# A change to a kernel

A Trainium2 kernel in raw Bass. Each change is traced through the code before it is run; then its result is given, and at the end why.

## The inputs

From the reference program:

~~~python
D_MODEL = 1024
BATCH = 1
SEQ = 128
DEPTH = 2
DEC_BATCH = 1
DEC_SEQ = 256
PAST_LEN = 128
GRID_W = 64
EPS = 1e-6
ATT_HEADS = 8
ATT_KV_HEADS = 2
HEAD_DIM = 64
ATT_GROUP = ATT_HEADS // ATT_KV_HEADS
ATT_W = ATT_HEADS * HEAD_DIM
KV_W = ATT_KV_HEADS * HEAD_DIM
ATT_COLS = ATT_W + 2 * KV_W
WINDOW = 128
BLK = 128
ROPE_BASE = 10000.0
RW_HEADS = 4
RW_HD = 64
RW_W = RW_HEADS * RW_HD
RW_W_RANK = 32
RW_A_RANK = 32
RW_G_RANK = 64
RW_COLS = 3 * RW_W + RW_W_RANK + RW_A_RANK + RW_G_RANK
RW_DECAY_SCALE = 0.606531
RW_GN_EPS = 64e-5
SSD_HEADS = 4
SSD_HD = 64
SSD_W = SSD_HEADS * SSD_HD
SSD_GROUPS = 2
SSD_STATE = 64
SSD_CONV_K = 3
SSD_CONV_DIM = SSD_W + 2 * SSD_GROUPS * SSD_STATE
SSD_CHUNK = 128
SSD_COLS = SSD_W + SSD_CONV_DIM + SSD_HEADS
IN_COLS = ATT_COLS + RW_COLS + SSD_COLS
MIX_W = ATT_W + RW_W + SSD_W
N_EXPERTS = 16
N_GROUPS = 4
EXP_PER_GROUP = N_EXPERTS // N_GROUPS
TOP_K = 2
D_FF = 256
MOE_BLK = 128
kernel_name = 'hybrid_diffusion_prefix_trunk_step'
~~~

The reference program's inputs, by name, type and shape:

~~~text
x_prompt: float32 [1, 128, 1024]
x_sample: float32 [1, 256, 1024]
cache_k: float32 [1, 2, 128, 2, 64]
cache_v: float32 [1, 2, 128, 2, 64]
state_rwkv: float32 [1, 2, 2, 4, 64, 64]
state_ssd: float32 [1, 2, 2, 4, 64, 64]
c: float32 [1, 1024]
c_ctx: float32 [1024]
w_mod: float32 [2, 1024, 6144]
b_mod: float32 [2, 6144]
norm1_w: float32 [2, 1024]
norm2_w: float32 [2, 1024]
w_in: float32 [2, 1024, 2436]
w_out: float32 [2, 1024, 1024]
q_norm_w: float32 [2, 64]
k_norm_w: float32 [2, 64]
attn_sink: float32 [2, 8]
rw_mu: float32 [2, 2, 896]
rw_w0: float32 [2, 2, 256]
rw_w_up: float32 [2, 2, 32, 256]
rw_a0: float32 [2, 2, 256]
rw_a_up: float32 [2, 2, 32, 256]
rw_g_up: float32 [2, 64, 256]
rw_k_k: float32 [2, 256]
rw_k_a: float32 [2, 256]
rw_r_k: float32 [2, 4, 64]
rw_ln_w: float32 [2, 256]
rw_ln_b: float32 [2, 256]
ssd_conv_w: float32 [2, 3, 512]
ssd_conv_b: float32 [2, 512]
ssd_dt_bias: float32 [2, 2, 4]
ssd_a_log: float32 [2, 2, 4]
ssd_d: float32 [2, 4]
ssd_norm_w: float32 [2, 256]
router_w: float32 [1024, 16]
router_bias: float32 [16]
exp_gate: float32 [2, 16, 1024, 256]
exp_up: float32 [2, 16, 1024, 256]
exp_down: float32 [2, 16, 256, 1024]
~~~

## The kernel

This version passes the check below. Parts that the changes do not touch are left out, as marked.

~~~python
import concourse.bass as bass
from concourse import mybir
from contextlib import ExitStack
DEPTH = 2
P = 128
D = 1024
KT = D // P
TILES = 3
COL = [0, P + 1, 2 * P + 1]
W = 3 * P + 1
LAT = COL[1]
SEGMENTS = [(0, 0, P), (1, LAT, W)]
EPS = 1e-6
GN_EPS = 64e-5
DECAY = 0.606531
NEG = -1e30
UQ, UK, UV, UR, URK, URV, ULORA, UZ, UX, UB, UC, UDT = 0, 4, 5, 6, 8, 10, 12, 13, 15, 17, 18, 19
U_TILES = 20
DT_ROWS = 64
EXPERTS = 16
GROUPS = 4
EXPERT_ITEMS = 3
TOP_K = 2
SLOT = 96
BLOCKS = (TILES * P * TOP_K - EXPERTS) // SLOT + EXPERTS
ITEM = 2048
GATHERED = 2
MOD_ITEMS, IN_ITEMS, OUT_ITEMS = 24, 10, 4
DENSE_ITEMS = MOD_ITEMS + IN_ITEMS + OUT_ITEMS
LAYER_ITEMS = DENSE_ITEMS + EXPERTS * EXPERT_ITEMS
SLOTS = 5
MOD_CHUNKS = 12
MOD_PLACES = ["start", "norm1", "sc0", "pv0", "pv1", "pv2", "batches", "ssd", "ys", "norm2", "rows"]
MOD_AT = {(0, "start"): 2, (0, "norm1"): 2, (0, "sc0"): 1, (0, "pv0"): 1, (0, "pv1"): 1, (0, "pv2"): 1, (0, "batches"): 3,
# ... lines 35 to 37 left out
AFTER_U = {6: "qk_squares", 8: "v_columns", 13: "rotation"}
def modulation_schedule():
    queue = [(l, c) for l in range(DEPTH) for c in range(MOD_CHUNKS)]
    out = {}
    for l in range(DEPTH):
        for place in MOD_PLACES:
            n = MOD_AT.get((l, place), 0)
            out[l, place], queue = queue[:n], queue[n:]
    assert not queue
    return out
MOD_SCHEDULE = modulation_schedule()
def modulation_steps(l, place):
    chunks = MOD_SCHEDULE[l, place]
    for i, chunk in enumerate(chunks):
        yield ("mod", *chunk)
        if i:
            yield ("modT", *chunks[i - 1])
    if chunks:
        yield ("modT", *chunks[-1])
RW_BATCHES = [(0, 0), (0, 1), (1, 0), (2, 1), (2, 0), (1, 1)]
STATE_BATCHES = 4
RW_STEPS = ["matrices", "power1", "power2", "power3", "power4", "transpose", "cross0", "merge0", "cross1",
            "merge1", "cross2", "merge2", "rhs", "solve", "output", "factors", "state"]
RW_ORDER = [(step, b) for pair in ((0, 1), (2, 3), (4, 5)) for step in RW_STEPS for b in pair
            if b < STATE_BATCHES or step not in ("factors", "state")]
SSD_STATES = [(0, 0), (0, 1), (1, 0), (2, 1)]
ATT_STEPS = [("scores", 0), ("scores", 1), ("values", 0), ("scores", 2), ("values", 1), ("values", 2)]
def columns(names):
    at, out = 0, {}
    for name, n in names:
        out[name] = (at, at + n)
        at += n
    return out, at
LAYER_COLS, LAYER_N = columns([
# ... lines 72 to 75 left out
CONST_COLS, CONST_N = columns([
# ... lines 77 to 83 left out
    def g(consumer, *key):
        plan.append((key, consumer))
    def fill(l, place):
        for step in modulation_steps(l, place):
            g("a" if step[0] == "mod" else "v", *step)
# ... lines 89 to 219 left out
BLOCKS_OF = [(BLOCKS + 1) // 2, BLOCKS // 2]
def loads_before(l, b):
    assert GATHERED % 2 == 0
    return l * (BLOCKS_OF[b % 2] - GATHERED // 2) + (b - GATHERED) // 2
def program(nc, a):
    fp32 = mybir.dt.float32
    ALU = mybir.AluOpType
    ACT = mybir.ActivationFunctionType
    X = mybir.AxisListType.X
    ctx = ExitStack()
    with ctx:
        def sb(name, n):
            return ctx.enter_context(nc.sbuf_tensor("sb_" + name, [P, n], fp32))
        def sem(name):
            return ctx.enter_context(nc.semaphore(name))
        def shaped(ap, *dims):
            names = [f"d{i}" for i in range(len(dims))]
            sizes = {k: v for k, v in zip(names[1:], dims[1:])}
            return ap.rearrange(f"p ({' '.join(names)}) -> p {' '.join(names)}", **sizes)
        ring = sb("ring", SLOTS * ITEM)
        xT = shaped(sb("xT", KT * W)[:, :], KT, W)
        hT_flat = sb("hT", KT * W)[:, :]
        hT = shaped(hT_flat, KT, W)
        u_flat = sb("u", U_TILES * (W + 2))[:, :]
        u = shaped(u_flat, U_TILES, W + 2)
        sq_flat = sb("sq", KT * W)[:, :]
        sq = shaped(sq_flat, KT, W)
# ... lines 247 to 251 left out
        mod = shaped(sb("mod", 96)[:, :], 48, 2)
        scale1 = shaped(sb("scale1", 16)[:, :], 8, 2)
        scale2 = shaped(sb("scale2", 16)[:, :], 8, 2)
        tmp = sb("tmp", 2 * W)
        mod_rows = [sb(f"mod_rows{i}", 512) for i in range(2)]
        cols = sb("cols", 32)
        AREN = 13776
# ... lines 259 to 263 left out
        rows = ctx.enter_context(nc.sbuf_tensor("sb_rows", [P, 2 * TILES], mybir.dt.uint32))
        block_expert = ctx.enter_context(nc.sbuf_tensor("sb_block_expert", [P, BLOCKS + 1], mybir.dt.int32))
        x_slots = nc.dram_tensor("x_slots", (BLOCKS * SLOT, D), fp32, kind="Internal").ap()
        y_slots = nc.dram_tensor("y_slots", (BLOCKS * SLOT, D), fp32, kind="Internal").ap()
        banks = [ctx.enter_context(nc.psum_tensor(f"bank{i}", [P, 512], fp32)) for i in range(8)]
        def carve(base, *dims):
            n = 1
            for x in dims:
                n *= x
            assert base[1] + n <= base[2], (base, dims)
            ap = base[0][:, base[1]:base[1] + n]
            base[1] += n
            return shaped(ap, *dims) if len(dims) > 1 else ap
# ... lines 277 to 352 left out
        def C(name, rows=slice(0, P)):
            lo, hi = CONST_COLS[name]
            return consts[rows, lo:hi]
        def Lp(name, rows=slice(0, P)):
            lo, hi = LAYER_COLS[name]
            return small[rows, lo:hi]
        def Lc(name, i, rows=slice(0, P)):
            lo = LAYER_COLS[name][0]
            return small[rows, lo + i:lo + i + 1]
        def bc(ap, dim, n):
            ap = ap.unsqueeze(dim)
            shape = list(ap.shape)
            shape[dim] = n
            return ap.broadcast_to(shape)
# ... lines 367 to 374 left out
        psum_filled = sem("psum_filled")
# ... lines 376 to 378 left out
        def open_bank(pe, *key):
            n = index[key]
            assert n == opened[0], (key, plan[opened[0]])
            opened[0] += 1
            if n >= 8:
                old, consumer = plan[n - 8]
                pe.wait_ge(psum_read[consumer], read_no[old])
            return banks[n % 8]
        def filled(eng, *key):
            eng.wait_ge(psum_filled, index[key] + 1)
            return banks[index[key] % 8]
        def read(*key):
            consumer = plan[index[key]][1]
            released[consumer] += 1
            assert read_no[key] == released[consumer], key
            return psum_read[consumer]
        def taken(eng, *key):
            eng.wait_ge(psum_read[plan[index[key]][1]], read_no[key])
        def blocks_used(eng, l):
            eng.wait_ge(blocks_ready, l + 1)
            return eng.value_load(block_expert[0:1, BLOCKS:BLOCKS + 1], min_val=0, max_val=BLOCKS)
        def block_groups(l, b):
            return index["gate", l, b], index["down", l, b, 1] + 1
        def reads_before(consumer, n):
            return sum(c == consumer for _, c in plan[:n])
        def skip_reads(eng, consumer, l, b):
            first, end = block_groups(l, b)
            before = reads_before(consumer, first)
            eng.wait_ge(psum_read[consumer], before)
            eng.nop().then_inc(psum_read[consumer], reads_before(consumer, end) - before)
        item_ready = [sem(f"weights_ready{i}") for i in range(SLOTS)]
        consts_loaded = sem("consts_loaded")
        cond_loaded = sem("cond_loaded")
        x_loaded = sem("x_loaded")
        small_loaded = sem("small_loaded")
        out_written = sem("out_written")
        gaps_cleared = sem("gaps_cleared")
        cond_ready = sem("cond_ready")
        xsq_ready = sem("xsq_ready")
        h_ready = sem("h_ready")
        qk_sq_ready = sem("qk_sq_ready")
        qn_ready = sem("qn_ready")
        rope_ready = sem("rope_ready")
        shifted_ready = sem("shifted_ready")
        exps_ready = sem("exps_ready")
        probs_ready = sem("probs_ready")
        kv_copied = sem("kv_copied")
        mixed_ready = sem("mixed_ready")
        lora_ready = sem("lora_ready")
        kk_sq_ready = sem("kk_sq_ready")
        bonus_in_ready = sem("bonus_in_ready")
        decay_arg_ready = sem("decay_arg_ready")
        decay_exp_ready = sem("decay_exp_ready")
        factors_ready = sem("factors_ready")
        state_ready = sem("state_ready")
# ... lines 434 to 461 left out
        def wait_stored(eng, l, b):
            if b < EXPERTS:
                eng.wait_ge(y_written[b % 2], 16 * (l * (EXPERTS // 2) + b // 2 + 1))
            else:
                eng.wait_ge(more_y_written[l][b - EXPERTS], 16)
# ... lines 467 to 472 left out
        def _(sp):
# ... lines 474 to 502 left out
            for n, (where, _) in enumerate(stream):
# ... lines 504 to 506 left out
                if n == 4:
                    sp.dma_start(xT, shaped(a["x"][:, :], KT, W)).then_inc(x_loaded, 16)
                    sp.dma_start(small[:, :], a["small"][0]).then_inc(small_loaded, 16)
                if kind == "expert":
# ... lines 511 to 527 left out
        def _(pool):
            pool.wait_ge(zeros_set, 1)
            filled(pool, "ms", 0, 1)
            pool.dma_start(x_slots.rearrange("(b p) c -> p b c", p=SLOT),
                           bc(ye[0][0:SLOT, :], 1, BLOCKS)).then_inc(slots_cleared, 16)
            pool.dma_start(y_slots[EXPERTS * SLOT:, :].rearrange("(b p) c -> p b c", p=SLOT),
                           bc(ye[0][0:SLOT, :], 1, BLOCKS - EXPERTS)).then_inc(slots_cleared, 16)
            for l in range(DEPTH):
                pool.wait_ge(kv_copied, 2 * (l + 1))
# ... lines 537 to 545 left out
                for k in range(2):
                    for t in range(TILES):
                        c = k * TILES + t
                        pool.indirect_dma_start(x_slots, bass.IndirectOffsetOnAxis(rows[:, c:c + 1], 0),
                                                h_tm[:, t, :], None).then_inc(scattered, 16)
                used = blocks_used(pool, l)
                def store_block(b):
                    taken(pool, "down", l, b, 0)
                    taken(pool, "down", l, b, 1)
                    done = y_written[b % 2] if b < EXPERTS else more_y_written[l][b - EXPERTS]
                    pool.dma_start(y_slots[b * SLOT:(b + 1) * SLOT, :], ye[b % 2][0:SLOT, :]).then_inc(done, 16)
# ... lines 557 to 566 left out
                for t in range(TILES):
                    for k, y in enumerate((y1, y2)):
                        c = k * TILES + t
                        pool.indirect_dma_start(y[:, t, :], None, y_slots,
                                                bass.IndirectOffsetOnAxis(rows[:, c:c + 1], 0))\
                            .then_inc(y_gathered[t], 16)
            taken(pool, "yt", DEPTH - 1, TILES - 1, 1)
            pool.dma_start(shaped(a["y"][:, :], KT, W), xT).then_inc(out_written, 16)
            pool.wait_ge(out_written, 16 * (4 * DEPTH + 1))
        @block.tensor
        def _(pe):
            items = [0]
            def next_item():
                n = items[0]
                pe.wait_ge(item_ready[n % SLOTS], 16 * (n // SLOTS + 1))
                items[0] += 1
                return ring[:, (n % SLOTS) * ITEM:(n % SLOTS + 1) * ITEM]
            def mm(out, lhsT, rhs, start=True, stop=True):
                return nc.tensor.matmul(out, lhsT, rhs, start=start, stop=stop, skip_group_check=True)
            def tr(out, in_, n=P):
                return nc.tensor.transpose(out, in_, C("ident")[0:n, 0:n])
            def mean_square(l, which):
                bank = open_bank(pe, "ms", l, which)
                pe.wait_ge(xsq_ready, 2 * l + which)
                for k in range(KT):
                    last = mm(bank[:, 0:W], C("ones"), sq[:, k, :], k == 0, k == KT - 1)
                last.then_inc(psum_filled, 1)
                fill(l, f"norm{which}")
            def project(item, off, src, kts, out, m=P):
                for k in range(kts):
                    last = mm(out, item[:, off + k * m:off + (k + 1) * m], src[:, k, :], k == 0, k == kts - 1)
                return last
            def fill(l, place):
                cv = shaped(scond[:, :], KT, 2)
                for kind, ml, c in modulation_steps(l, place):
                    bank = open_bank(pe, kind, ml, c)
                    if kind == "mod":
                        if (ml, c) == (0, 0):
                            pe.wait_ge(cond_ready, 1)
                        for i in range(2):
                            item = shaped(next_item(), 4, 512)
                            for k in range(4):
                                last = mm(bank[0:2, :], cv[:, 4 * i + k, :], item[:, k, :], i + k == 0, i + k == 4)
                    else:
                        if (ml, c) == (0, 0):
                            pe.wait_ge(consts_loaded, 16)
                        taken(pe, "mod", ml, c)
                        for i in range(4):
                            last = tr(bank[:, 2 * i:2 * i + 2], mod_rows[c % 2][0:2, i * P:(i + 1) * P], 2)
                    last.then_inc(psum_filled, 1)
            def in_projection(l):
                pe.wait_ge(h_ready, 4 * l + 2)
                for c in range(U_TILES):
                    if c % 2 == 0:
                        item = next_item()
                    bank = open_bank(pe, "u", l, c)
                    m = DT_ROWS if c == UDT else P
                    project(item, (c % 2) * KT * P, hT, KT, bank[0:m, 0:W], m).then_inc(psum_filled, 1)
                    after_u(l, AFTER_U.get(c))
            def after_u(l, step):
                for i in range(5 if step == "qk_squares" else 0):
                    bank = open_bank(pe, "qkms", l, i)
                    pe.wait_ge(qk_sq_ready, l + 1)
                    mm(bank[:, 0:W], C("head"), sq[:, i, :]).then_inc(psum_filled, 1)
                if step == "v_columns":
                    bank = open_bank(pe, "vt", l)
                    taken(pe, "u", l, UV)
                    for t in range(TILES):
                        last = tr(bank[:, t * P:(t + 1) * P], u[:, UV, 1 + COL[t]:1 + COL[t] + P])
                    last.then_inc(psum_filled, 1)
                for i in range(5 if step == "rotation" else 0):
                    bank = open_bank(pe, "rope", l, i)
                    pe.wait_ge(qn_ready, 5 * l + i + 1)
                    mm(bank[:, 0:2 * P], C("rot"), qn[:, i, LAT:W]).then_inc(psum_filled, 1)
            def attention(l):
                def att_scores(t):
                    c0 = COL[t]
                    for h in range(8):
# ... lines 645 to 651 left out
                        else:
                            mm(bank[:, 0:2 * P], q, qn[p:p + 64, 4, LAT:W])
                            last = mm(bank[:, 2 * P:3 * P], q, Lp("kc", slice(p, p + 64)))
                        last.then_inc(psum_filled, 1)
# ... lines 656 to 686 left out
            def rwkv_inputs(l):
# ... lines 688 to 699 left out
                for i in range(2):
                    bank = open_bank(pe, "kkn", l, i)
                    pe.wait_ge(kk_sq_ready, l + 1)
                    mm(bank[:, 0:W], C("head"), sq[:, i, :]).then_inc(psum_filled, 1)
                for i in range(2):
                    bank = open_bank(pe, "bon", l, i)
                    pe.wait_ge(bonus_in_ready, l + 1)
                    mm(bank[:, 0:W], C("head"), sq[:, 2 + i, :]).then_inc(psum_filled, 1)
                for i in range(2):
                    bank = open_bank(pe, "rvt", l, i)
# ... lines 710 to 712 left out
            def four(bank, lhsT, rhs):
                for j in range(4):
                    last = mm(bank[:, j * P:(j + 1) * P], lhsT[:, j, :], rhs[:, j, :])
                last.then_inc(psum_filled, 1)
# ... lines 717 to 824 left out
            def rwkv_norm(l):
                for i in range(2):
                    bank = open_bank(pe, "gnm", l, i)
                    pe.wait_ge(gn_in_ready, l + 1)
                    mm(bank[:, 0:W], C("head"), y_rw[:, i, :]).then_inc(psum_filled, 1)
                for i in range(2):
                    bank = open_bank(pe, "gnv", l, i)
                    pe.wait_ge(gn_sq_ready, l + 1)
                    mm(bank[:, 0:W], C("head"), sq[:, i, :]).then_inc(psum_filled, 1)
            def ssd(l):
                fill(l, "ssd")
# ... lines 836 to 847 left out
                for t in range(TILES):
# ... lines 849 to 853 left out
                    for g in range(2):
                        bank = open_bank(pe, "gt", l, t, g)
                        p = 64 * g
                        mm(bank[:, 0:P], u[p:p + 64, UB, 1 + COL[t]:1 + COL[t] + P],
                           u[p:p + 64, UC, 1 + COL[t]:1 + COL[t] + P]).then_inc(psum_filled, 1)
                for s, (t, d) in enumerate(SSD_STATES):
                    bank = open_bank(pe, "hst", l, s)
# ... lines 861 to 867 left out
                for t in range(TILES):
# ... lines 869 to 873 left out
                    for g in range(2):
                        bank = open_bank(pe, "ys", l, t, g)
                        for hh in range(2):
# ... lines 877 to 881 left out
                            if t > 0:
                                for d in range(2):
                                    r, q = 4 * d + h, 64 * g
                                    first = t == 1 + d
                                    src = shaped(Lp("sssd"), 4, 64) if first else h_mid
                                    hs = src[q:q + 64, 2 * d + hh, :]
                                    last = mm(out, hs, ce[q:q + 64, r, (t - 1) * P:t * P], False, d == 1)
                        last.then_inc(psum_filled, 1)
                bank = open_bank(pe, "yms", l)
                pe.wait_ge(gated_sq_ready, l + 1)
                for i in range(2):
                    last = mm(bank[:, 0:W], C("ones"), sq[:, i, :], i == 0, i == 1)
                last.then_inc(psum_filled, 1)
            def out_projection(l):
                taken(pe, "pv", l, 2)
                pe.wait_ge(mix_ready, l + 1)
                for n in range(KT):
                    if n % 2 == 0:
                        item = next_item()
                    bank = open_bank(pe, "out", l, n)
                    project(item, (n % 2) * KT * P, o, KT, bank[:, 0:W]).then_inc(psum_filled, 1)
            def moe(l):
                bank = open_bank(pe, "lg", l)
                pe.wait_ge(h_ready, 4 * l + 4)
                rw_ = shaped(C("router"), KT, 16)
                for t in range(TILES):
                    for k in range(KT):
                        last = mm(bank[:, 16 * t:16 * t + 16], hT[:, k, COL[t]:COL[t] + P], rw_[:, k, :],
                                  k == 0, k == KT - 1)
                last.then_inc(psum_filled, 1)
                for t in range(TILES):
                    for k in range(2):
                        bank = open_bank(pe, "hm", l, t, k)
                        for i in range(4):
                            last = tr(bank[:, i * P:(i + 1) * P], hT[:, 4 * k + i, COL[t]:COL[t] + P])
                        last.then_inc(psum_filled, 1)
                bank = open_bank(pe, "pos", l)
                pe.wait_ge(assigned_ready, l + 1)
                for t in range(TILES):
                    for i in range(t):
                        mm(bank[:, 16 * t:16 * t + 16], C("ones"), rt[:, 16, 16 * i:16 * i + 16], i == 0, False)
                    mm(bank[:, 16 * t:16 * t + 16], C("rw0")[:, 0:P], rt[:, 16, 16 * t:16 * t + 16], t == 0, True)
                for i in range(TILES):
# ... lines 925 to 969 left out
                for b in range(EXPERTS, BLOCKS):
                    with pe.If(used > b):
                        expert_block(b)
                    with pe.Else():
                        first, end = block_groups(l, b)
                        pe.wait_ge(psum_filled, first)
                        for consumer in "av":
                            pe.wait_ge(psum_read[consumer], reads_before(consumer, first))
                        pe.nop().then_inc(psum_filled, end - first)
                for t in range(TILES):
                    for k in range(2):
# ... lines 981 to 1003 left out
        def _(act):
            chain = [0]
            def link(ins):
                chain[0] += 1
                ins.then_inc(chain_a, 1)
                act.wait_ge(chain_a, chain[0])
            def f(out, in_, func, **kw):
                return nc.scalar.activation(out, in_, func, **kw)
            def root(out, n, eps, *key):
                bank = filled(act, *key)
                f(out, bank[:, 0:W], ACT.Sqrt, bias=C(eps), scale=1.0 / n).then_inc(read(*key), 1)
            def fill(l, place):
                for ml, c in MOD_SCHEDULE[l, place]:
                    bank = filled(act, "mod", ml, c)
                    f(mod_rows[c % 2][0:2, :], bank[0:2, :], ACT.Copy).then_inc(read("mod", ml, c), 1)
            def squares(l, which):
                if which == 2:
                    taken(act, "out", l, KT - 1)
                elif l:
                    taken(act, "yt", l - 1, TILES - 1, 1)
                else:
                    act.wait_ge(consts_loaded, 16)
                    act.wait_ge(x_loaded, 16)
                f(sq, xT, ACT.Square).then_inc(xsq_ready, 1)
                root(tmp[:, 0:W], D, "eps", "ms", l, which)
                fill(l, f"norm{which}")
            def after_u(l, step):
                if step == "qk_squares":
                    for i in range(5):
                        root(qn[:, i, :], 64, "eps", "qkms", l, i)
                elif step == "v_columns":
                    bank = filled(act, "vt", l)
                    f(v_tm, shaped(bank[:, 0:3 * P], 3, P), ACT.Copy).then_inc(read("vt", l), 1)
            def attention(l):
                def exps(t):
                    n, c = (3 * P if t else P), 64 * t
                    act.wait_ge(shifted_ready, TILES * l + t + 1)
                    for h in range(8):
                        f(scores[t % 2][:, h, 0:n], scores[t % 2][:, h, 0:n], ACT.Exp,
                          bias=att_cols[:, c + 8 + h:c + 9 + h], accum_out=att_cols[:, c + 16 + h:c + 17 + h])
                    f(att_cols[:, c + 32:c + 40], att_cols[:, c + 24:c + 32], ACT.Exp).then_inc(exps_ready, 1)
                def copies(t):
                    n = 3 * P if t else P
                    if t:
                        filled(act, "pv", l, t - 1)
                    for h in range(8):
                        bank = filled(act, "pT", l, t, h)
                        f(probsT[:, h, 0:n], bank[:, 0:n], ACT.Copy).then_inc(read("pT", l, t, h), 1)
                    bank = filled(act, "pv", l, t)
                    f(o[:, 0:4, COL[t]:COL[t] + P], shaped(bank[:, :], 4, P), ACT.Copy)\
                        .then_inc(read("pv", l, t), 1)
# ... lines 1055 to 1062 left out
            def rwkv_inputs(l):
# ... lines 1064 to 1079 left out
                for d in range(2):
# ... lines 1081 to 1084 left out
                    f(kb[:, 0, d, :, :], incl, ACT.Exp, scale=-s)
                f(decay_half, half_total, ACT.Exp, scale=DECAY).then_inc(decay_exp_ready, 1)
            def ssd_steps(l):
                z = dt_t[0:DT_ROWS, :]
                raw = u[0:DT_ROWS, UDT, 1:W + 1]
                b1 = Lc("dtb", 0, slice(0, DT_ROWS))
                taken(act, "u", l, UDT)
                link(f(dta[0:DT_ROWS, :], raw, ACT.Abs, bias=b1))
                f(z, raw, ACT.Relu, bias=b1)
                f(neg_a[0:DT_ROWS, 0:1], Lc("alog", 0, slice(0, DT_ROWS)), ACT.Exp)
                link(f(dta[0:DT_ROWS, :], dta[0:DT_ROWS, :], ACT.Exp, scale=-1.0))
                f(dta[0:DT_ROWS, :], dta[0:DT_ROWS, :], ACT.Ln, bias=1.0).then_inc(dt_parts, 1)
            def rwkv_step(l, step, b):
                s = b % 2
                kind, k = step[:5], step[-1]
                def copy(out, *key):
                    bank = filled(act, *key)
                    n = out.shape[1] * out.shape[2]
                    f(out, shaped(bank[:, 0:n], out.shape[1], out.shape[2]), ACT.Copy).then_inc(read(*key), 1)
# ... lines 1104 to 1113 left out
            def ssd(l):
# ... lines 1115 to 1121 left out
                taken(act, "cs", l, 7)
                f(ce, le[:, :, LAT:W], ACT.Exp).then_inc(lat_decay_ready, 1)
                for t in range(TILES):
                    bank = filled(act, "xt", l, t)
# ... lines 1126 to 1132 left out
            def moe(l):
                bank = filled(act, "lg", l)
                f(rt[:, 1, :], bank[:, 0:48], ACT.Sigmoid).then_inc(read("lg", l), 1)
                for t in range(TILES):
                    for k in range(2):
                        bank = filled(act, "hm", l, t, k)
                        f(h_tm[:, t, 512 * k:512 * k + 512], bank[:, :], ACT.Copy).then_inc(read("hm", l, t, k), 1)
                fill(l, "rows")
                def copy_block(b):
                    for k in range(2):
                        bank = filled(act, "xb", l, b, k)
                        f(xbT[b % 2][:, 4 * k:4 * k + 4, :], shaped(bank[:, 0:4 * SLOT], 4, SLOT), ACT.Copy)\
                            .then_inc(read("xb", l, b, k), 1)
                def expert_block(b):
                    bank = filled(act, "gate", l, b)
                    if b:
                        taken(act, "up", l, b - 1)
                    f(sg, bank[:, 0:2 * SLOT], ACT.Silu).then_inc(read("gate", l, b), 1)
                    if b + 1 < BLOCKS:
                        copy_block(b + 1)
                    bank = filled(act, "down", l, b, 0)
                    if b >= 2:
                        wait_stored(act, l, b - 2)
                    f(ye[b % 2][0:SLOT, 0:512], bank[0:SLOT, :], ACT.Copy).then_inc(read("down", l, b, 0), 1)
                copy_block(0)
                used = blocks_used(act, l)
                for b in range(EXPERTS):
                    expert_block(b)
                for b in range(EXPERTS, BLOCKS):
                    with act.If(used > b):
                        expert_block(b)
                    with act.Else():
                        skip_reads(act, "a", l, b)
            act.wait_ge(cond_loaded, 16)
            f(scond[:, :], cond[:, :], ACT.Silu).then_inc(cond_ready, 1)
            for l in range(DEPTH):
# ... lines 1169 to 1172 left out
                for c in range(U_TILES):
# ... lines 1174 to 1177 left out
                    if c == UK + 1:
                        for i in range(5):
                            taken(act, "u", l, i)
                        f(sq[:, 0:5, :], u[:, 0:5, 1:W + 1], ACT.Square).then_inc(qk_sq_ready, 1)
                    after_u(l, AFTER_U.get(c))
                act.wait_ge(conv_ready, l + 1)
# ... lines 1184 to 1194 left out
                for i in range(2):
                    root(tmp[:, i * W:(i + 1) * W], 64, "eps_gn", "gnv", l, i)
                fill(l, "ssd")
                ssd(l)
                root(tmp[:, 0:W], 256, "eps", "yms", l)
                squares(l, 2)
                moe(l)
        @block.vector
        def _(dve):
            v = nc.vector
            chain = [0]
            def link(ins):
                chain[0] += 1
                ins.then_inc(chain_v, 1)
                dve.wait_ge(chain_v, chain[0])
            def tt(out, x, y, op):
                return v.tensor_tensor(out, x, y, op)
            def stt(out, x, s, y, op0, op1):
                return v.scalar_tensor_tensor(out, x, s, y, op0, op1)
            def ts(out, x, s1, s2, op0, op1=None):
                return v.tensor_scalar(out, x, s1, s2, op0, op1) if op1 is not None else \
                    v.tensor_scalar(out, x, s1, None, op0)
            def norm(l, which):
                scale, shift = (scale1, 0) if which == 1 else (scale2, 24)
                taken(dve, "ms", l, which)
                link(v.reciprocal(tmp[:, 0:W], tmp[:, 0:W]))
                link(tt(hT, xT, bc(tmp[:, 0:W], 1, KT), ALU.mult))
                fill(l, f"norm{which}")
                for g, lo, hi in SEGMENTS:
                    for k in range(KT):
                        last = ts(hT[:, k, lo:hi], hT[:, k, lo:hi], scale[:, k, g:g + 1],
                                  mod[:, shift + k, g:g + 1], ALU.mult, ALU.add)
                    last.then_inc(h_ready, 1)
            def fill(l, place):
                for ml, c in MOD_SCHEDULE[l, place]:
                    bank = filled(dve, "modT", ml, c)
                    out = mod[:, 4 * c:4 * c + 4, :]
                    bm = bc(C(f"bmod{ml}")[:, 4 * c:4 * c + 4], 2, 2)
                    tt(out, shaped(bank[:, 0:8], 4, 2), bm, ALU.add).then_inc(read("modT", ml, c), 1)
                    for scale, name, last_chunk in ((scale1, "n1", 3), (scale2, "n2", 9)):
                        if c == last_chunk:
                            taken(dve, "modT", ml, c)
                            sc = mod[:, 4 * c - 4:4 * c + 4, :]
                            link(stt(scale, sc, 1.0, bc(C(f"{name}_{ml}"), 2, 2), ALU.add, ALU.mult))
            def qk_norm(l):
                for i in range(5):
                    taken(dve, "qkms", l, i)
                    link(v.reciprocal(qn[:, i, :], qn[:, i, :]))
                    stt(qn[:, i, :], u[:, i, 1:W + 1], Lc("kw" if i == 4 else "qw", 0), qn[:, i, :],
                        ALU.mult, ALU.mult).then_inc(qn_ready, 1)
                dve.wait_ge(qn_ready, 5 * (l + 1))
                v.tensor_copy(new_k[l][:, :], qn[:, 4, 0:P]).then_inc(kv_copied, 1)
                taken(dve, "u", l, UV)
                v.tensor_copy(new_v[l][:, :], u[:, UV, 1:P + 1]).then_inc(kv_copied, 1)
            def rotation(l):
                for i in range(5):
                    bank = filled(dve, "rope", l, i)
                    link(tt(tmp[:, 0:2 * P], bank[:, 0:2 * P], C("sin"), ALU.mult))
                    tt(qn[:, i, LAT:W], qn[:, i, LAT:W], C("cos"), ALU.mult).then_inc(read("rope", l, i), 1)
                    taken(dve, "rope", l, i)
                    last = tt(qn[:, i, LAT:W], qn[:, i, LAT:W], tmp[:, 0:2 * P], ALU.add)
                    if i < 4:
                        link(last)
                last.then_inc(rope_ready, 1)
# ... lines 1259 to 1283 left out
                def probabilities(t):
                    n, c = (3 * P if t else P), 64 * t
                    sc = scores[t % 2]
                    dve.wait_ge(exps_ready, TILES * l + t + 1)
                    link(tt(att_cols[:, c + 40:c + 48], att_cols[:, c + 16:c + 24], att_cols[:, c + 32:c + 40],
                            ALU.add))
                    link(v.reciprocal(att_cols[:, c + 48:c + 56], att_cols[:, c + 40:c + 48]))
                    tt(sc[:, :, 0:n], sc[:, :, 0:n], bc(att_cols[:, c + 48:c + 56], 2, n), ALU.mult)\
                        .then_inc(probs_ready, 1)
# ... lines 1293 to 1315 left out
            def rwkv_inputs(l):
# ... lines 1317 to 1323 left out
                dve.wait_ge(bonus_in_ready, l + 1)
                tt(sq[:, 0:2, :], kdir, kdir, ALU.mult).then_inc(kk_sq_ready, 1)
                taken(dve, "kkn", l, 1)
                link(v.reciprocal(tmp[:, :], tmp[:, :]))
# ... lines 1328 to 1366 left out
                dve.wait_ge(factors_ready, l + 1)
            def scale_state(t, d, src):
                for i in range(2):
                    k = 2 * d + i
                    ts(S_til[:, k, :], src[:, k, :], decay_half[:, k, t:t + 1], None, ALU.mult)
                    for half in range(2):
                        q = slice(64 * half, 64 * half + 64)
                        last = ts(S_diag[q, k, half, :], src[q, k, :], decay_half[q, k, t:t + 1], None, ALU.mult)
                return last
            def rwkv_step(l, step, b):
# ... lines 1377 to 1379 left out
                if step == "matrices":
                    if t > 0:
                        src = shaped(Lp("srw"), 4, 64) if b < STATE_BATCHES else S_lat
                        scale_state(t, d, src).then_inc(state_ready, 1)
                    if b == 0:
                        v.memset(S_diag, 0.0)
# ... lines 1386 to 1394 left out
                    tt(pwT[s], g4[s][:, :, 2, :], bc(C("inv")[:, 0:P], 1, 4), ALU.mult)
                    tt(inv[s], pw[s], bc(C("ident"), 1, 4), ALU.add).then_inc(matrices_ready, 1)
                elif kind == "power" and k != "1":
                    bank = filled(dve, "t", l, b, int(k))
# ... lines 1399 to 1445 left out
            def rwkv_norm(l):
# ... lines 1447 to 1449 left out
                for i in range(2):
                    bank = filled(dve, "gnm", l, i)
                    stt(y_rw[:, i, :], bank[:, 0:W], -1.0 / 64, y_rw[:, i, :], ALU.mult, ALU.add).then_inc(read("gnm", l, i), 1)
                taken(dve, "gnm", l, 1)
                tt(sq[:, 0:2, :], y_rw, y_rw, ALU.mult).then_inc(gn_sq_ready, 1)
                taken(dve, "gnv", l, 1)
                link(v.reciprocal(tmp[:, :], tmp[:, :]))
# ... lines 1457 to 1465 left out
            def ssd_convolution(l):
                for c in range(UX, UDT):
                    taken(dve, "u", l, c)
                cw = Lp("cw")
                for j in range(4):
                    last = ts(conv[:, j, :], u[:, UX + j, 1:W + 1], cw[:, 4 + j:5 + j], Lc("cb", j),
                              ALU.mult, ALU.add)
                link(last)
                for j in range(4):
                    last = stt(conv[:, j, :], u[:, UX + j, 0:W], cw[:, j:j + 1], conv[:, j, :], ALU.mult, ALU.add)
                link(last)
                for j in range(4):
                    last = stt(conv[:, j, :], u[:, UX + j, 2:W + 2], cw[:, 8 + j:9 + j], conv[:, j, :],
                               ALU.mult, ALU.add)
                last.then_inc(conv_ready, 1)
            def ssd_steps(l):
                R = slice(0, DT_ROWS)
# ... lines 1483 to 1486 left out
                B = slice(32, 64)
# ... lines 1488 to 1496 left out
            def ssd(l):
# ... lines 1498 to 1565 left out
                link(tt(y_ssd, y_ssd, u[:, UZ:UZ + 2, 1:W + 1], ALU.mult))
                tt(sq[:, 0:2, :], y_ssd, y_ssd, ALU.mult).then_inc(gated_sq_ready, 1)
                taken(dve, "yms", l)
                link(v.reciprocal(tmp[:, 0:W], tmp[:, 0:W]))
# ... lines 1570 to 1573 left out
                last.then_inc(mix_ready, 1)
            def add_gated(bank, n, first):
                for g, lo, hi in SEGMENTS:
                    last = stt(xT[:, n, lo:hi], bank[:, lo:hi], mod[:, first + n, g:g + 1], xT[:, n, lo:hi],
                               ALU.mult, ALU.add)
                return last
# ... lines 1580 to 1583 left out
                def g3(k):
                    return shaped(rt[:, k, :], TILES, 16)
                def g4v(k):
                    return shaped(rt[:, k, :], TILES, 4, 4)
                link(tt(g3(2), g3(1), bc(C("rbias"), 1, TILES), ALU.add))
                q = g4v(2)
                def small4(k):
                    return rt[:, k, 0:12].rearrange("p (t g) -> p t g", t=TILES)
# ... lines 1592 to 1600 left out
                def first_max(x, rank, n, w1, w2, w3):
                    m = rt[:, w1, 0:TILES]
                    link(v.tensor_reduce(m, x, X, ALU.max))
                    link(tt(w2, x, bc(m, 2, n), ALU.is_equal))
                    link(tt(w2, w2, bc(C(rank), 1, TILES), ALU.mult))
                    link(v.tensor_reduce(m, w2, X, ALU.max))
                    link(tt(w3, w2, bc(m, 2, n), ALU.is_equal))
# ... lines 1608 to 1653 left out
            def moe(l):
                def expert_block(b):
                    taken(dve, "gate", l, b)
                    bank = filled(dve, "up", l, b)
                    tt(hid[b % 2].rearrange("p f n -> p (f n)"), sg, bank[:, 0:2 * SLOT], ALU.mult)\
                        .then_inc(read("up", l, b), 1)
                    bank = filled(dve, "down", l, b, 1)
                    if b >= 2:
                        wait_stored(dve, l, b - 2)
                    v.tensor_copy(ye[b % 2][0:SLOT, 512:D], bank[0:SLOT, :]).then_inc(read("down", l, b, 1), 1)
                used = blocks_used(dve, l)
                for b in range(EXPERTS):
                    expert_block(b)
                for b in range(EXPERTS, BLOCKS):
                    with dve.If(used > b):
                        expert_block(b)
                    with dve.Else():
                        skip_reads(dve, "v", l, b)
                for t in range(TILES):
                    dve.wait_ge(y_gathered[t], 32 * (l + 1))
                    link(ts(y1[:, t, :], y1[:, t, :], w12[:, 0, t:t + 1], None, ALU.mult))
                    stt(y1[:, t, :], y2[:, t, :], w12[:, 1, t:t + 1], y1[:, t, :], ALU.mult, ALU.add)\
                        .then_inc(y_summed, 1)
                for t in range(TILES):
                    g = min(t, 1)
                    for k in range(2):
                        bank = filled(dve, "yt", l, t, k)
                        for i in range(4):
                            n = 4 * k + i
                            out = xT[:, n, COL[t]:COL[t] + P]
                            last = stt(out, bank[:, i * P:(i + 1) * P], mod[:, 40 + n, g:g + 1], out,
                                       ALU.mult, ALU.add)
                        last.then_inc(read("yt", l, t, k), 1)
                taken(dve, "yt", l, TILES - 1, 1)
# ... lines 1688 to 1690 left out
            v.memset(ye[0], 0.0).then_inc(zeros_set, 1)
            link(v.memset(o[:, :, P:LAT], 0.0))
            v.memset(cols[:, :], 0.0).then_inc(gaps_cleared, 1)
            dve.wait_ge(gaps_cleared, 1)
            dve.wait_ge(consts_loaded, 16)
            dve.wait_ge(x_loaded, 16)
            for l in range(DEPTH):
                fill(l, "start")
                dve.wait_ge(small_loaded, 16 * (l + 1))
                norm(l, 1)
                if l:
                    v.memset(u[:, :, 0:1], 0.0)
                    v.memset(u[:, :, W + 1:W + 2], 0.0)
                for c in range(U_TILES):
                    if c % 2 == 0:
                        bank = filled(dve, "u", l, c)
                        v.tensor_copy(u[:, c, 1:W + 1], bank[:, 0:W]).then_inc(read("u", l, c), 1)
                    if c == UC + 1 - UC % 2:
                        ssd_convolution(l)
                    if AFTER_U.get(c) == "qk_squares":
                        qk_norm(l)
                    elif AFTER_U.get(c) == "rotation":
                        rotation(l)
                        token_shift(l)
                attention(l)
                rwkv_inputs(l)
                ssd_steps(l)
                fill(l, "batches")
                for step, b in RW_ORDER:
                    rwkv_step(l, step, b)
                rwkv_norm(l)
                fill(l, "ssd")
                ssd(l)
# ... lines 1724 to 1730 left out
def constants():
    import numpy as np
    i = np.arange(P)
    row, col = i[:, None], i[None, :]
    same = lambda n: (row // n == col // n).astype(np.float32)
    rot = np.zeros((P, P), np.float32)
# ... lines 1737 to 1766 left out
def tokens(prompt, sample):
    import numpy as np
    out = np.zeros((P, KT, W), np.float32)
    out[:, :, 0:P] = prompt.T.reshape(KT, P, P).transpose(1, 0, 2)
    out[:, :, LAT:] = sample.T.reshape(KT, P, 2 * P).transpose(1, 0, 2)
    return out.reshape(P, KT * W)
def by_feature(v):
    return v.reshape(-1, P).T
def kernel(**inputs):
# ... lines 1776 to 1779 left out
    def tiles_of(w):
        k, n = w.shape
        return w.reshape(k // P, P, n // P, P).transpose(2, 1, 0, 3).reshape(n // P, P, k)
# ... lines 1783 to 1788 left out
        def put(t):
            nonlocal n
            t = t.reshape(-1, ITEM // t.shape[2], P, t.shape[2]).transpose(0, 2, 1, 3).reshape(-1, P, ITEM)
            weights[n:n + len(t)] = t
            n += len(t)
# ... lines 1794 to 1811 left out
    for l in range(DEPTH):
        def s(name, v, rows=slice(0, P)):
            lo, hi = LAYER_COLS[name]
            small[l][rows, lo:hi] = v
        s("qw", np.tile(x["q_norm_w"][l], 2)[:, None])
        s("kw", np.tile(x["k_norm_w"][l], 2)[:, None])
# ... lines 1818 to 1837 left out
        lo = LAYER_COLS["lora"][0]
# ... lines 1839 to 1851 left out
    for name, (lo, hi) in CONST_COLS.items():
# ... lines 1853 to 1860 left out
    a = {k: nc.dram_tensor(k, v.shape, f32, kind="ExternalInput").ap() for k, v in arrays.items()}
    a.update({k: nc.dram_tensor(k, v, f32, kind="ExternalOutput").ap() for k, v in shapes.items()})
# ... lines 1863 to 1871 left out
~~~

## The check

Each version is built for the chip and then run in the instruction-level simulator with its race detector on. The run must end, and the outputs must be finite and agree with the reference within bounds. A version can fail by a data race, a semaphore race, a deadlock, NaN or inf, wrong values, a read of memory that it has not written, or a refusal by the build. The simulator fills memory that was never written with NaN and refuses most reads of bytes that still belong to an earlier tile. The race detector takes semaphore waits and drains, with what follows from them, as order. Queue order serves between TensorE's matmuls and transposes, except in the row-tile case below; on another engine it does not order a compute instruction's write after an earlier compute instruction's read, whatever the distance. It also counts as data races, when nothing orders them, two engines on one PSUM bank and 32-partition quadrant, reads included; two matmuls from different row tiles of one tiling mode into one bank and quadrant; and two Pool instructions in which different Q7 cores both read or both write the same 16 partitions, the cores being counted from each operand's start partition. A wait on an engine's compute instruction covers its earlier compute instructions. Most reads of SBUF or PSUM bytes last written under another tensor's name are refused, padding included.

## Change 1, to the kernel above

~~~diff
--- before.py
+++ after.py
@@ -415,6 +415,7 @@
         gaps_cleared = sem("gaps_cleared")
         cond_ready = sem("cond_ready")
         xsq_ready = sem("xsq_ready")
+        h_scaled = sem("h_scaled")
         h_ready = sem("h_ready")
         qk_sq_ready = sem("qk_sq_ready")
         qn_ready = sem("qn_ready")
@@ -587,13 +588,15 @@
                 return nc.tensor.transpose(out, in_, C("ident")[0:n, 0:n])
             def mean_square(l, which):
                 bank = open_bank(pe, "ms", l, which)
-                pe.wait_ge(xsq_ready, 2 * l + which)
                 for k in range(KT):
+                    pe.wait_ge(xsq_ready, KT * (2 * l + which - 1) + k + 1)
                     last = mm(bank[:, 0:W], C("ones"), sq[:, k, :], k == 0, k == KT - 1)
                 last.then_inc(psum_filled, 1)
                 fill(l, f"norm{which}")
-            def project(item, off, src, kts, out, m=P):
+            def project(item, off, src, kts, out, m=P, ready=None):
                 for k in range(kts):
+                    if ready is not None:
+                        pe.wait_ge(h_ready, ready + k + 1)
                     last = mm(out, item[:, off + k * m:off + (k + 1) * m], src[:, k, :], k == 0, k == kts - 1)
                 return last
             def fill(l, place):
@@ -615,13 +618,13 @@
                             last = tr(bank[:, 2 * i:2 * i + 2], mod_rows[c % 2][0:2, i * P:(i + 1) * P], 2)
                     last.then_inc(psum_filled, 1)
             def in_projection(l):
-                pe.wait_ge(h_ready, 4 * l + 2)
                 for c in range(U_TILES):
                     if c % 2 == 0:
                         item = next_item()
                     bank = open_bank(pe, "u", l, c)
                     m = DT_ROWS if c == UDT else P
-                    project(item, (c % 2) * KT * P, hT, KT, bank[0:m, 0:W], m).then_inc(psum_filled, 1)
+                    project(item, (c % 2) * KT * P, hT, KT, bank[0:m, 0:W], m,
+                            KT * 2 * l if c == 0 else None).then_inc(psum_filled, 1)
                     after_u(l, AFTER_U.get(c))
             def after_u(l, step):
                 for i in range(5 if step == "qk_squares" else 0):
@@ -902,10 +905,11 @@
                     project(item, (n % 2) * KT * P, o, KT, bank[:, 0:W]).then_inc(psum_filled, 1)
             def moe(l):
                 bank = open_bank(pe, "lg", l)
-                pe.wait_ge(h_ready, 4 * l + 4)
                 rw_ = shaped(C("router"), KT, 16)
                 for t in range(TILES):
                     for k in range(KT):
+                        if t == 0:
+                            pe.wait_ge(h_ready, KT * (2 * l + 1) + k + 1)
                         last = mm(bank[:, 16 * t:16 * t + 16], hT[:, k, COL[t]:COL[t] + P], rw_[:, k, :],
                                   k == 0, k == KT - 1)
                 last.then_inc(psum_filled, 1)
@@ -1018,15 +1022,25 @@
                     f(mod_rows[c % 2][0:2, :], bank[0:2, :], ACT.Copy).then_inc(read("mod", ml, c), 1)
             def squares(l, which):
                 if which == 2:
-                    taken(act, "out", l, KT - 1)
+                    for n in range(KT):
+                        taken(act, "out", l, n)
+                        f(sq[:, n, :], xT[:, n, :], ACT.Square).then_inc(xsq_ready, 1)
                 elif l:
                     taken(act, "yt", l - 1, TILES - 1, 1)
                 else:
                     act.wait_ge(consts_loaded, 16)
                     act.wait_ge(x_loaded, 16)
-                f(sq, xT, ACT.Square).then_inc(xsq_ready, 1)
+                if which == 1:
+                    f(sq, xT, ACT.Square).then_inc(xsq_ready, KT)
                 root(tmp[:, 0:W], D, "eps", "ms", l, which)
                 fill(l, f"norm{which}")
+                first = 0 if which == 1 else 24
+                for k in range(KT):
+                    act.wait_ge(h_scaled, KT * (2 * l + which - 1) + k + 1)
+                    for g, lo, hi in SEGMENTS:
+                        last = f(hT[:, k, lo:hi], hT[:, k, lo:hi], ACT.Identity,
+                                 bias=mod[:, first + k, g:g + 1])
+                    last.then_inc(h_ready, 1)
             def after_u(l, step):
                 if step == "qk_squares":
                     for i in range(5):
@@ -1215,16 +1229,17 @@
                 return v.tensor_scalar(out, x, s1, s2, op0, op1) if op1 is not None else \
                     v.tensor_scalar(out, x, s1, None, op0)
             def norm(l, which):
-                scale, shift = (scale1, 0) if which == 1 else (scale2, 24)
+                scale = scale1 if which == 1 else scale2
                 taken(dve, "ms", l, which)
+                if which == 1:
+                    v.memset(hT[:, :, P:LAT], 0.0)
                 link(v.reciprocal(tmp[:, 0:W], tmp[:, 0:W]))
-                link(tt(hT, xT, bc(tmp[:, 0:W], 1, KT), ALU.mult))
                 fill(l, f"norm{which}")
-                for g, lo, hi in SEGMENTS:
-                    for k in range(KT):
-                        last = ts(hT[:, k, lo:hi], hT[:, k, lo:hi], scale[:, k, g:g + 1],
-                                  mod[:, shift + k, g:g + 1], ALU.mult, ALU.add)
-                    last.then_inc(h_ready, 1)
+                for k in range(KT):
+                    for g, lo, hi in SEGMENTS:
+                        last = stt(hT[:, k, lo:hi], xT[:, k, lo:hi], scale[:, k, g:g + 1], tmp[:, lo:hi],
+                                   ALU.mult, ALU.mult)
+                    last.then_inc(h_scaled, 1)
             def fill(l, place):
                 for ml, c in MOD_SCHEDULE[l, place]:
                     bank = filled(dve, "modT", ml, c)
@@ -1705,7 +1720,7 @@
                     if c % 2 == 0:
                         bank = filled(dve, "u", l, c)
                         v.tensor_copy(u[:, c, 1:W + 1], bank[:, 0:W]).then_inc(read("u", l, c), 1)
-                    if c == UC + 1 - UC % 2:
+                    if c == UC:
                         ssd_convolution(l)
                     if AFTER_U.get(c) == "qk_squares":
                         qk_norm(l)
~~~

### Trace

1. Hunks in order.
   - New semaphore `h_scaled`.
   - `mean_square`: the single `xsq_ready` wait becomes one per k. `project` gains `ready`, a per-k wait on `h_ready`.
   - `in_projection`: the head wait goes; c == 0 passes `KT * 2 * l`.
   - `moe` on PE: the head wait goes; t == 0 waits per k.
   - `squares` on ACT: for which 2, a wait on `out` n and a Square of `xT[:, n, :]` for each n. For which 1, one Square increments by KT. Then 16 Identity activations add `mod` to `hT` and increment `h_ready`.
   - `norm` on DVE: memset of the `hT` gap for which 1, no whole-tile product, `stt` per k and segment into `hT`, incrementing `h_scaled`.
   - `ssd_convolution` is called at `c == UC`.

2. `xsq_ready` counts. ACT adds 8 at (0,1), eight times 1 at (0,2), 8 at (1,1), eight times 1 at (1,2), giving totals 8, 16, 24, 32. PE waits `KT * (2 * l + which - 1) + k + 1`: 1..8, 9..16, 17..24, 25..32. At (0,2), k = 3 the wait is 12, reached by the Square of n = 3, which writes `sq[:, 3, :]`, the slice read. At (1,1) all eight waits pass on the one +8. Only ACT increments, so no second producer can meet a wait.

3. `h_scaled` and `h_ready` counts. DVE adds 8 to `h_scaled` per norm, on the segment-1 `stt`, which covers segment 0 before it. ACT waits 1..8, 9..16, 17..24, 25..32. ACT then adds 8 to `h_ready` per norm. PE waits 0+k+1 in `in_projection(0)`, 8+k+1 in `moe(0)`, 16+k+1 in `in_projection(1)`, 24+k+1 in `moe(1)`. The `ready` value at l = 0 is 0, and the test is `is not None`, so the waits are emitted. Items c > 0 and tiles t > 0 follow the k = 7 wait on the PE queue. A waiter on `h_ready` in lines left out cannot be checked; every printed one was converted.

4. Can the early Squares for which 2 overwrite `sq` while it is in use? `taken(act, "out", l, 0)` needs DVE to have consumed output 0, hence PE to have filled it. Matmuls complete in program order per the Trainium skill's TensorE page, so the `yms` reads of `sq[:, 0:2]` are over. DVE's own accesses to `sq` up to `gated_sq_ready` precede its release of `out` 0. While ACT squares tile n, DVE may write `xT[:, n+1, :]`, a disjoint slice. The release line for `out` is left out; the old code used that same release for n = 7. The question closes.

5. Does the memset come too early? It stands after `taken(dve, "ms", l, which)`. For l = 1, that ACT release follows PE's `ms`, which follows all of PE's `moe(0)` reads of `hT`. DVE's own earlier work is covered through `yt` → ACT → `xsq_ready` → PE → `ms`. Columns `P:LAT` are 128:129, one gap column. For its RAW, the reciprocal's `link` covers the memset, and the later `h_scaled` increments cover it for ACT and, through `h_ready`, for PE.

6. Is the gap value right? Formerly it was `xT` gap times the reciprocal root, and `tokens` leaves that column zero; `SEGMENTS` add no shift there. Zero now as well. For which 2 no write touches the gap, and whatever `hT_flat` held may remain. Printed readers in `moe` take `COL[t]:COL[t] + P`, that is 0:128, 129:257, 257:385; none contains 128. The gap closes.

7. Values: (xT · scale) · tmp, then + mod. The old form was (xT · tmp) · scale + mod: the same up to fp32 rounding. Bias start is 0 for which 1 and 24 for which 2, the old `shift`. Operands are SBUF fp32: `stt` takes two tensors and a [P, 1] scalar, all starting in partition 0. ACT computes func(scale·in + bias) with a per-partition bias, and Identity is the linear form.

8. Who writes `mod` before ACT reads it? DVE's `fill` runs at "start" and "norm1" (chunks 0..3 for layer 0) before the `stt` that increments `h_scaled`, so ACT's wait covers them. The scales are linked inside `fill`. For the reverse order, a later `fill` writing `mod` or `scale1` waits for a `modT` bank that PE fills after passing the `h_ready` waits in `in_projection` or `lg`, hence after ACT's reads and DVE's `stt`. This covers "sc0" and "rows" alike.

9. `tmp` and `xT` are now read by unlinked `stt`s up to the end of the norm. The next `tmp` writer is `rotation`: it first waits for `rope`, whose PE work waited on `qn_ready`, incremented by DVE after the `stt`s. ACT's next `root` into `tmp` comes much later, after ACT itself waited on `h_scaled`. `xT` is next written at `out` or `yt`, both filled by PE after `h_ready`. All are ordered.

10. Can the new ACT wait deadlock? ACT performs its `mod` copies in `fill` before waiting on `h_scaled`. PE's norm `fill` needs those copies and the DVE/ACT releases of banks eight groups back, not `h_ready`. DVE needs `modT` and then issues the `stt`s without waiting on ACT's shift work. Then ACT shifts and PE proceeds with k = 0. No cycle. In `squares(l, 2)`, DVE's `out` handling does not wait on the Squares.

11. `ssd_convolution`: UC is 18, so the old test was c == 19, the new one c == 18. DVE copies 18 just before the call. At c = 19, odd, DVE did nothing else, and `AFTER_U` has neither 18 nor 19. The DVE sequence is unchanged. Its waits on 15 and 17 are on ACT copies that need nothing from the convolution.

12. Is the +8 on an ACT instruction acceptable? The Trainium skill's overview states that compute semaphores step by 1, while the existing `skip_reads` and the Else branch put larger steps on a nop. That leaves a small risk at the build, not a shown fault.

13. Weighing: counts agree in all four norms, and reads and overwrites are ordered both ways. The riskiest new access is ACT's in-place write of `hT` using `mod`, closed by `act.wait_ge(h_scaled, KT * (2 * l + which - 1) + k + 1)` ahead of it and PE's per-k `h_ready` wait behind it. The forecast is a pass, with residual doubt on unseen `h_ready` waiters and the +8.

Verdict before the run: it passes the check (chance of passing: 88 in 100).

### Result

The version passed the check.

## Why change 1 passed

A near version read memory that it had not written, or went out of bounds:

~~~text
RuntimeError: Attempt to read data for sbuf tensor sb_hT (id: 8) accessed memory that's partially uninitialized
~~~

From that version to this one:

~~~diff
--- before.py
+++ after.py
@@ -1232,4 +1232,6 @@
                 scale = scale1 if which == 1 else scale2
                 taken(dve, "ms", l, which)
+                if which == 1:
+                    v.memset(hT[:, :, P:LAT], 0.0)
                 link(v.reciprocal(tmp[:, 0:W], tmp[:, 0:W]))
                 fill(l, f"norm{which}")
~~~

The place most easily broken is column 128 of `hT`, the gap `P:LAT`. Before the change, `tt(hT, xT, bc(tmp[:, 0:W], 1, KT), ALU.mult)` wrote all 385 columns, gap included. The new `stt` and Identity instructions cover only `SEGMENTS`, columns 0 to 127 and 129 to 384. Yet `project` still multiplies the full `src[:, k, :]`, called with `hT` and `bank[0:m, 0:W]`, so each in-projection matmul reads column 128.

The line that keeps this right is `v.memset(hT[:, :, P:LAT], 0.0)` under `which == 1`. It precedes the linked reciprocal on DVE. DVE's `h_scaled` and then ACT's `h_ready` carry that order to PE.

The near version lacks only the `if which == 1:` and that memset. Its run stopped on a read of `sb_hT` that was "partially uninitialized". The message names the tensor, not the instruction; the reader is likely the first `project` matmul of layer 0. The rule, from the stated check and the message, is that a matmul's read of never-written memory fails, whether or not that column matters later.

Zero is also the former value: `tokens` leaves the `xT` gap at zero and `SEGMENTS` add nothing there. The value feeds `u` through `v.tensor_copy(u[:, c, 1:W + 1], bank[:, 0:W])`, and the convolution reads it as a neighbour of tokens on both sides.

The trace in hindsight. The forecast was right. Steps 5 and 6 decide it: they place the memset, order it and find its value. They never name `project` as the full-width reader, and step 13 ranks the `hT`/`mod` access as riskiest instead of the gap.

Step 9 is false in "The next `tmp` writer is `rotation`": that holds for norm 1 only. After norm 2 of layer 0, the next printed writer is ACT's `root` in `squares(1, 1)`, ordered through `yt`.

Step 10's "DVE's `out` handling does not wait on the Squares", step 4's release of `out` and step 11's ACT copies rest on left-out lines. The pass settles for build and simulator the increment of `KT` on one activation and the unseen `h_ready` waiters; for the chip it settles nothing.

To carry over. When a whole-tile write is split into segment writes, list the columns that no segment covers and check that any remaining full-width reader finds them written first, with the value they had before.
